# A change to a kernel

A Trainium2 kernel in raw Bass. Each change is traced through the code before it is run; then its result is given, and at the end why.

## The inputs

From the reference program:

~~~python
D_MODEL = 2048
BATCH = 1
SEQ = 256
DEPTH = 2
N_MIXERS = 2
POOL_WINDOWS = (2, 4, 8, 16)
N_POOL_GROUPS = 4
POOL_GROUP_DIM = D_MODEL // N_POOL_GROUPS
ATTN_PATTERNS = ((128, 1), (512, 4), (2048, 16))
N_ATTN_GROUPS = 3
HEAD_DIM = 128
N_SLOTS = 8
GROUP_WIDTH = N_SLOTS * HEAD_DIM
QKV_WIDTH = 3 * N_ATTN_GROUPS * GROUP_WIDTH
BLOCK = 128
N_TOTAL_HEADS = N_ATTN_GROUPS * N_SLOTS
D_FF = 4 * D_MODEL
LN_EPS = 1e-5
DEEPNORM_ALPHA = (2 * DEPTH) ** 0.25
DEEPNORM_BETA = (8 * DEPTH) ** -0.25
N_POOL_LAYERS = (DEPTH + 1) // 2
N_ATTN_LAYERS = DEPTH // 2
DEPTH_2 = 1
MIX_WIDTH = D_MODEL
SSM_WIDTH = MIX_WIDTH // 2
SSM_GROUP = 16
SSM_GROUPS = SSM_WIDTH // SSM_GROUP
SSM_STATE = 64
DT_MIN = 1e-3
DT_MAX = 1e-1
QK_NOPE_DIM = 128
QK_ROPE_DIM = 64
V_HEAD_DIM = 128
MLA_WIDTH = MIX_WIDTH - SSM_WIDTH
MLA_HEADS = MLA_WIDTH // V_HEAD_DIM
Q_LORA_RANK = D_MODEL // 4
KV_LORA_RANK = D_MODEL // 8
ROPE_THETA = 10000.0
Q_BLOCK = 128
CONV_WIDTH = 3
RMS_EPS = 1e-6
def setup_inputs(seed=0):
    out = dict(first_inputs(seed))
    for name, value in second_inputs(seed + 1).items():
        if name != "x":
            out[name + "_2"] = value
    return out
def setup_inputs(seed=0):
    import zlib
    import numpy as np
    out = dict(_drawn_inputs(seed))
    spreads = {}
    factors = {'attn_norm_w_2': 3.322,
     'ssm_lambda_re_2': 200.0,
     'ssm_lambda_im_2': 32.088,
     'ssm_log_dt_2': 35.856,
     'ssm_b_re_2': 44.576,
     'ssm_b_im_2': 45.088,
     'ssm_c_re_2': 44.448,
     'ssm_c_im_2': 44.68,
     'ssm_b_glu_2': 3.357}
    for name, (base, spread) in spreads.items():
        noise = np.random.default_rng([zlib.crc32(name.encode()), seed]).standard_normal(out[name].shape)
        drawn = base * np.exp(spread * noise) if base else spread * noise
        out[name] = __import__('jax').numpy.asarray(drawn.astype(out[name].dtype))
    for name, factor in factors.items():
        out[name] = (out[name] * factor).astype(out[name].dtype)
    return out
~~~

## The kernel

This version passes the check below. Parts that the changes do not touch are left out, as marked.

~~~python
from contextlib import ExitStack
import concourse.bass as bass
from concourse import mybir
F32 = mybir.dt.float32
F32R = mybir.dt.float32r
I32 = mybir.dt.int32
ALU = mybir.AluOpType
ACT = mybir.ActivationFunctionType
AX = mybir.AxisListType
P = 128
T = 256
D = 2048
DT = D // P
# ... lines 14 to 17 left out
CW = 2048
# ... lines 19 to 28 left out
PAD = 16
# ... lines 30 to 33 left out
SCAN_DVE = 12
# ... lines 35 to 66 left out
CONSTS = (("ident", P), ("causal", 384), ("slope", 24), ("twin", P),
          ("count", 4 * PAD), ("freq", 1), ("turns", 1), ("quarter", 1), ("right", 1), ("sign", 1), ("ln_eps", 1), ("rms_eps", 1), ("gated_eps", 1))
# ... lines 69 to 90 left out
X_PARTS = ((0, 2), (2, 4), (4, 8), (8, 12), (12, 16))
W_PARTS = ((0, 0, 1), (0, 1, 2), (0, 2, 3), (0, 3, 4), (1, 0, 2), (1, 2, 4), (2, 0, 2), (2, 2, 4), (3, 0, 2), (3, 2, 4))
ENDS = [n for n, (_, _, j1) in enumerate(W_PARTS) if j1 == 4]
INNER = {n: i for i, n in enumerate(n for n in range(len(W_PARTS)) if n not in ENDS)}
WITH_X = {0: 0, 2: 1, 4: 2, 6: 3, 8: 4}
# ... lines 96 to 112 left out
class Steps:
    def __init__(self, eng, sem):
        self.eng, self.sem, self.n, self.it, self.per = eng, sem, 0, None, 0
# ... lines 116 to 118 left out
    def settle(self):
        if self.it is None:
            self.eng.wait_ge(self.sem, self.n)
        else:
            self.eng.wait_ge(self.sem, self.it * self.per + self.n)
    def enter(self, it, per):
        self.it, self.per, self.start = it, per, self.n
    def leave(self, times):
        assert self.n - self.start == self.per, (self.n - self.start, self.per)
        self.it = None
        self.n = self.start + self.per * times
def build(nc, x_t, x_rows, gain_rows, weights, ssm_compact, ssm_skip, features, consts, dist_table, ssm_lam, positions, out):
    with ExitStack() as ctx:
        def sem(name):
            return ctx.enter_context(nc.semaphore(name))
# ... lines 134 to 170 left out
        x_in = at("x_in", 32, [P, DT, T])
# ... lines 172 to 184 left out
        u_pad = at("u_pad", 48, [P, 4, 4, PAD + T])
        pool_turns = at("pool_turns", 88, [P, 2, 512])
        win_a = at("win_a", 65, [P, 4, PAD + T])
        win_b = at("win_b", 69.25, [P, 4, PAD + T])
# ... lines 189 to 244 left out
        mla_hi = at("mla_hi", 73, [P, 8, T], F32R)
        mla_lo = at("mla_lo", 81, [P, 8, T], F32R)
        ps = ctx.enter_context(nc.psum_tensor("ps", [P, 8, 512], F32))
        drive_dram = nc.dram_tensor("drive_tables", (PAIRS, P, 2 * P), F32, kind="Internal").ap()
        read_dram = nc.dram_tensor("read_tables", (PAIRS, P, 3 * P), F32, kind="Internal").ap()
        def half(bank, h):
            return ps[:, bank, h * T:(h + 1) * T]
        def block_ps(b):
            return ps[:, 2 * b:2 * b + 2, :].rearrange("p b (h t) -> p (b h) t", t=T)
        def wait_used(eng, q, s=SLOTS - 1):
            eng.wait_ge(chunk_used, q * SLOTS + (SLOTS + s + 1))
        def up_quad(q0, g, per):
            return q0 if isinstance(g, int) and g == 0 else g * per + (q0 - 1)
        def m_buf(slot, a, b):
            return m_io[:, slot % 2, a:b, :].rearrange("p a t -> p (a t)")
        def fcol(name, i):
            return feat[:, bass.ds(FEAT[name] + i, 1)]
        def ccol(name, a=0, n=None, rows=P):
            n = dict(CONSTS)[name] - a if n is None else n
            return const[0:rows, CONST[name] + a:CONST[name] + a + n]
        landed = [sem(f"landed{i}") for i in range(SLOTS)]
# ... lines 266 to 272 stand in the diff
        tail_done, tok_var, tok_std, tok_xc, tok_turned, tok_y, x_scaled, row_used = (
            sem(n) for n in ("tail_done", "tok_var", "tok_std", "tok_xc", "tok_turned", "tok_y", "x_scaled", "row_used"))
        rows_landed = {n: sem("rows_landed_" + n) for n in ("mix0", "mlp0", "mix1", "mlp1", "final")}
        rows_biased, rows_squared, first_rstd = sem("rows_biased"), sem("rows_squared"), sem("first_rstd")
        block_free = sem("block_free")
        final_gained, final_rstd, final_scaled = sem("final_gained"), sem("final_rstd"), sem("final_scaled")
        down_free = sem("down_free")
        up_made, up_turned, up_moved = sem("up_made"), sem("up_turned"), sem("up_moved")
        rows_made, rows_staged, rows_turned = sem("rows_made"), sem("rows_staged"), sem("rows_turned")
        hidden_ready, hidden_hi, hidden_lo = sem("hidden_ready"), sem("hidden_hi"), sem("hidden_lo")
        conv_start, conv_done, sig_ready = sem("conv_start"), sem("conv_done"), sem("sig_ready")
        pad_ready, summed, pooled, pooled_hi, pooled_lo = (sem(n) for n in ("pad_ready", "summed", "pooled", "pooled_hi", "pooled_lo"))
        y_hi, y_lo, powers_ready = sem("y_hi"), sem("y_lo"), sem("powers_ready")
        norm_sq, norm_var, norm_std, norm_y, norm_hi, norm_lo = (
            sem(n) for n in ("norm_sq", "norm_var", "norm_std", "norm_y", "norm_hi", "norm_lo"))
        qk_made, qk_turned, qk_moved, v_ready = (sem(n) for n in ("qk_made", "qk_turned", "qk_moved", "v_ready"))
        scores_done, shift_ready, exp_done, prob_ready = sem("scores_done"), sem("shift_ready"), sem("exp_done"), sem("prob_ready")
        turned, turned_copied, head_done, head_hi, head_lo = (sem(n) for n in ("turned", "turned_copied", "head_done", "head_hi", "head_lo"))
        compact_landed, skip_landed, job_ready, job_turned, job_lags, job_copied, lags_copied, inner_ready, reads_stored, drive_stored, inner_stored = (
            sem(n) for n in ("compact_landed", "skip_landed", "job_ready", "job_turned", "job_lags", "job_copied", "lags_copied",
                             "inner_ready", "reads_stored", "drive_stored", "inner_stored"))
# ... lines 294 to 297 left out
            sem(n) for n in ("drive_done", "state_copied", "scan_done", "scan_rest_done", "y_done", "y_ready"))
        x_tail_free, mla_sq, mla_var, mla_root = sem("x_tail_free"), sem("mla_sq"), sem("mla_var"), sem("mla_root")
        ssm_sq, ssm_var, ssm_root, ssm_high, ssm_low, y_other = (sem(n) for n in ("ssm_sq", "ssm_var", "ssm_root", "ssm_high", "ssm_low", "y_other"))
        gelu_ready, gelu_hi_ready, gelu_lo_ready, glu_sig, gated = (
            sem(n) for n in ("gelu_ready", "gelu_hi_ready", "gelu_lo_ready", "glu_sig", "gated"))
        v_made, v_copied = sem("v_made"), sem("v_copied")
        m_q, m_q_copied, m_kv_copied, k_wave_ready, rope_done, rope_ready, m_score, m_shift, m_exp, m_prob, m_turned, m_pt, m_out, m_out_copied = (
            sem(n) for n in ("m_q", "m_q_copied", "m_kv_copied", "k_wave_ready", "rope_done", "rope_ready", "m_score", "m_shift", "m_exp", "m_prob",
                             "m_turned", "m_pt", "m_out", "m_out_copied"))
        act_steps, dve_steps, pool_steps = sem("act_steps"), sem("dve_steps"), sem("pool_steps")
        source = {"q": [(block_free, 2 + BLOCK["proj"] + 3)], "kv": [(block_free, 2 + BLOCK["proj"] + 4)]}
        def norm_tmp(name):
            return {"q": q_tmp, "kv": kv_tmp}[name][:]
        def norm_ps(name):
            return half({"q": 0, "kv": 1}[name], 0)
        def down_ps(nb):
            return ps[:, 4 + 2 * (nb % 2):6 + 2 * (nb % 2), :]
        def fill_bank(kind, nb):
            n = FILL[kind, nb]
            return 0 if n == 5 else 2 if n >= 6 and n % 2 == 0 else 6
        def rows_of(a, nb):
# ... lines 319 to 324 stand in the diff
        def scan_hop(eng, step, tmp, pairs, n, prev, cur, level, m):
            a, b = (tmp[:, i, 0:2 * n * m].rearrange("p (r s b) -> p r s b", r=2, s=n) for i in range(2))
            re = hop[:, level, 0:1, pairs].unsqueeze(3).to_broadcast([P, 2, n, m])
            cross = hop[:, level, 1:3, pairs].unsqueeze(3).to_broadcast([P, 2, n, m])
            step(eng.tensor_tensor(a, prev, re, ALU.mult))
            step(eng.tensor_tensor(b, prev[:, ::-1], cross, ALU.mult))
            step.settle()
            step(eng.tensor_tensor(a, a, b, ALU.add))
            step.settle()
            step(eng.tensor_tensor(cur, cur, a, ALU.add))
            step.settle()
        def scan_steps(eng, step, tmp, first, n, j0, j1):
            pairs = slice(first, first + n)
            sv = scan_view(pairs)
            for j in range(j0, j1):
                scan_hop(eng, step, tmp, pairs, n, sv[:, :, :, j - 1], sv[:, :, :, j], 0, 8)
        def scan_levels(eng, step, tmp, first, n):
            pairs = slice(first, first + n)
            ends = scan_view(pairs)[:, :, :, ROUND - 1]
            for level in range(3):
                d = 1 << level
                scan_hop(eng, step, tmp, pairs, n, ends[:, :, :, 0:8 - d], ends[:, :, :, d:8], 1 + level, 8 - d)
        def scan_carry(eng, step, tmp, first, n):
# ... lines 348 to 350 left out
            for r, (pa, pb, o) in enumerate(((pow_re, pow_im, ALU.subtract), (pow_im, pow_re, ALU.add))):
                tgt = sv[:, r, :, 0:m, 1:8]
                step(eng.tensor_tensor(fa, pa[:, pairs, 0:m].unsqueeze(3).to_broadcast(shape),
                                       sv[:, 0, :, m, 0:m].unsqueeze(2).to_broadcast(shape), ALU.mult))
                step(eng.tensor_tensor(fb, pb[:, pairs, 0:m].unsqueeze(3).to_broadcast(shape),
                                       sv[:, 1, :, m, 0:m].unsqueeze(2).to_broadcast(shape), ALU.mult))
                step.settle()
                step(eng.tensor_tensor(tgt, tgt, fa, ALU.add))
                step.settle()
                step(eng.tensor_tensor(tgt, tgt, fb, o))
                step.settle()
        def scan_shift(eng, step, first, n):
            pairs = slice(first, first + n)
            step(eng.memset(state[:, :, pairs, 0:1], 0.0))
            step(eng.tensor_copy(state[:, :, pairs, 1:8], state[:, :, pairs, 8 * ROUND:8 * ROUND + 7]))
            step.settle()
        def times(eng, step, tmp, re, nim, re0, nim0, f_re, f_im, f_nim):
            for out_, fa, fb in ((re, f_re, f_im), (nim, f_nim, f_re)):
                step(eng.tensor_tensor(out_, re0, fa, ALU.mult))
                step(eng.tensor_tensor(tmp, nim0, fb, ALU.mult))
                step.settle()
                step(eng.tensor_tensor(out_, out_, tmp, ALU.add))
                step.settle()
        def copy_y(op, hf, n, rest, low=None):
            a, k = n // 4, n % 4
            banks, tiles = (slice(4, 6), slice(0, 4)) if hf == 0 else (slice(6, 7), slice(4, 6)) if (rest if low is None else low) else (slice(7, 8), slice(6, 8))
            src = ps[32 * k:32 * k + 32, banks, :].rearrange("p n (c a x) -> p (n c) a x", c=2, a=4)[:, :, a].rearrange(
                "p c (j b) -> p c j b", j=ROUND)
            dst = y_mix[32 * a:32 * a + 32, tiles, :].rearrange("p c (b j k) -> p c k j b", j=ROUND, k=STEP)[:, :, k]
            return op(dst, src, *rest)
        @block.sync
        def _(sp):
            def load(q, s, width=CW):
# ... lines 384 to 400 stand in the diff
                    for s in range(SLOTS):
                        load(q, s, widths[s])
            def load_row(name):
                sp.dma_start(row[name][:], gain_rows[ROWS[name]].partition_broadcast(P)).then_inc(rows_landed[name[:-2]], 16)
            load_quads(1, 2)
            sp.dma_start(const[:], consts).then_inc(const_landed, 16)
            load_quads(2, 3)
            sp.dma_start(feat[:], features).then_inc(feat_landed, 16)
            sp.dma_start(lam[:], ssm_lam).then_inc(lam_landed, 16)
            sp.dma_start(pos_i, positions.partition_broadcast(P)).then_inc(lam_landed, 16)
            sp.dma_start(dist[:].rearrange("p g c -> p (g c)"), dist_table).then_inc(dist_landed, 16)
            sp.dma_start(resid[:], x_rows.rearrange("(a p) c -> p a c", p=P)).then_inc(resid_landed, 16)
            load_quads(3, QUAD["mlp0"] + 2)
            sp.wait_ge(y_lo, 4)
            wait_used(sp, QUAD["pool_group"])
            load_row("mix0_g")
            load_row("mix0_b")
            load_quads(QUAD["mlp0"] + 2, QUAD["attn"] + 2)
            sp.wait_ge(drive_stored, 16 + 16 * JOBS)
            sp.wait_ge(reads_stored, 32 + 32 * JOBS)
            sp.wait_ge(inner_stored, 16 + 16 * JOBS)
            load_row("mlp0_g")
            load_quads(QUAD["attn"] + 2, QUAD["attn"] + 6)
            sp.wait_ge(row_used, 1)
            load_row("mlp0_b")
            load_quads(QUAD["attn"] + 6, QUAD["mlp1"] + 2)
            wait_used(sp, QUAD["attn_out"] + 1)
# ... lines 428 to 432 left out
            def load_drive(b):
                sp.dma_start(drive_tab[:, b % 3], drive_dram[8 * b:8 * b + 8].rearrange("n p c -> p n c")
                             .rearrange("p n (r c) -> p n r c", r=2)).then_inc(drive_landed[b % 3], 16)
            def load_read(hf):
                sp.dma_start(read_tab[:], read_dram[16 * hf:16 * hf + 16].rearrange("n p c -> p n c")
# ... lines 438 to 442 left out
            sp.wait_ge(norm_lo, LO0["attn2"] + 8)
# ... lines 444 to 446 left out
            sp.wait_ge(drive_done, 2)
            load_drive(3)
            load_mixer(10, 15)
            sp.wait_ge(drive_done, 8)
            load_read(0)
            load_mixer(15, 18)
            sp.wait_ge(y_done, 1)
# ... lines 454 to 456 left out
            sp.wait_ge(norm_lo, LO0["ffn2"] + 8)
# ... lines 458 to 460 left out
            for h in range(2):
                c = slice(1024 * h, 1024 * h + 1024)
                sp.wait_ge(tok_y, 2 * h + 2)
                sp.dma_start(ov[:, 0, c], out_rows[:, 0, c]).then_inc(out_landed, 16)
            for nb in (1, 3):
                c = slice(512 * nb, 512 * nb + 512)
                sp.wait_ge(tok_y, 4 + nb // 2 + 1)
                sp.dma_start(ov[:, 1, c], out_rows[:, 1, c]).then_inc(out_landed, 16)
            sp.wait_ge(out_landed, 96)
        @block.scalar
        def _(act):
            step = Steps(act, act_steps)
            def hi1(q, s, width=CW):
                act.wait_ge(landed[s], q * 16 + 16)
                act.wait_ge(chunk_used, q * SLOTS + (s + 1))
                act.activation(whi[:, s, 0:width], raw[:, s, 0:width], ACT.Copy).then_inc(hi_ready, 1)
            def hi4(q, widths=(CW,) * 4):
                for s in range(SLOTS):
                    hi1(q, s, widths[s])
# ... lines 480 to 493 left out
            def norm_high(name, dst_hi):
# ... lines 495 to 498 left out
                for p in range(PIECES[k]):
                    act.wait_ge(norm_y, t0 + p + 1)
                    act.activation(dst_hi[:, p * w:p * w + w, :], y[:, p * w:p * w + w, :], ACT.Copy).then_inc(norm_hi, 1)
# ... lines 502 to 504 left out
            def x_piece(name, y, tt, p):
# ... lines 506 to 510 left out
                for i in range(4):
                    k = 4 * p + i
                    o, turned_x = y[:, p, i, :], ps[:, TURNED_IN[name][tt][p], i * P:i * P + P]
                    if bias is None:
                        ins = act.activation(o, turned_x, ACT.Copy, scale=fcol(gain, g0 + k))
# ... lines 516 to 519 left out
                act.activation(xhi[:, 4 * p:4 * p + 4, tt * P:tt * P + P], y[:, p], ACT.Copy).then_inc(norm_hi, 1)
            def stage(tt):
# ... lines 522 to 525 left out
                act.activation(staged[:, tt, :], ps[:, ROWED_IN["attn2"] + tt, :], ACT.Copy).then_inc(rows_staged, 1)
            def move_up(b, dst, turns, func):
                act.wait_ge(up_turned, b * 2 + 2)
                for i in range(4):
                    for j in range(4):
                        src = turns[32 * i:32 * i + 32].rearrange("p t (k q c) -> p q t k c", q=4, c=32)[:, j]
                        to = dst[32 * j:32 * j + 32].rearrange("p k (t i c) -> p i t k c", t=2, c=32)[:, i]
                        ins = act.activation(to, src, func)
# ... lines 534 to 561 left out
            def table_out(j, last=False):
# ... lines 563 to 572 left out
                for i in range(STEP):
                    rows = slice(32 * i, 32 * i + 32)
                    ins = act.activation(lag_out[rows, :, 32 * i:P], ps[rows, 3, 0:256].rearrange("p (e c) -> p e c", e=2)[:, :, 0:P - 32 * i],
                                         ACT.Copy)
# ... lines 577 to 579 left out
                if last:
                    ins = act.activation(drive_out[:].rearrange("p e r c -> p (e r c)"), ps[:, 2, :], ACT.Copy)
                else:
                    for i in range(4):
                        for k in range(STEP):
                            ins = act.activation(drive_out[32 * k:32 * k + 32, :, :, 32 * i:32 * i + 32].rearrange("p e r c -> p (e r) c"),
                                                 drive_turns[32 * i:32 * i + 32, :, k, :], ACT.Copy)
# ... lines 587 to 592 left out
            def mlp(name, tables=False):
# ... lines 594 to 600 left out
                def split(g, last=False):
# ... lines 602 to 604 left out
                    act.activation(last_hi[:] if last else hid_hi[:], hid[:], ACT.Copy).then_inc(hidden_hi, 1)
                hi4(q0 + 1)
                activate(0)
                split(0)
                with act.Fori(0, n - 2) as g:
                    hi4(g * 2 + (q0 + 2))
# ... lines 611 to 618 left out
                hi4(q0 + 2 * n - 2)
                activate(n - 1)
                split(n - 1, True)
                for s in range(SLOTS):
                    if tables and s == 2:
                        table_out(n - 2)
                    hi1(q0 + 2 * n - 1, s)
                if tables:
                    inner_store(n - 2)
                    row_sqrt(name, 0, "ln_eps")
                    table_out(JOBS - 1, True)
                    inner_store(n - 1)
            def x_high(n):
                k0, k1 = X_PARTS[n]
                act.wait_ge(x_landed[n], 16)
                act.activation(xhi[:, k0:k1, :], x_in[:, k0:k1, :], ACT.Copy).then_inc(x_hi_ready, 1)
            def part_high(n):
                s, j0, j1 = W_PARTS[n]
                c = slice(512 * j0, 512 * j1)
                act.wait_ge(landed[s] if n in ENDS else piece_landed[INNER[n]], 16)
                act.activation(whi[:, s, c], raw[:, s, c], ACT.Copy).then_inc(hi_ready if n in ENDS else piece_hi, 1)
            for n in range(len(W_PARTS)):
# ... lines 641 to 660 stand in the diff
                    wait_used(act, QUAD["pool_group"], g - 3)
                act.activation(pool_hi[g % 3][:], win_a[:, :, PAD:PAD + T] if (4 - g) % 2 else win_b[:, :, PAD:PAD + T],
                               ACT.Copy).then_inc(pooled_hi, 1)
            def mixed_high(g):
                grp = 3 - g
# ... lines 666 to 684 stand in the diff
            hi1(g0, 0)
            hi1(g0, 1)
            pooled_high(2)
# ... lines 688 to 693 stand in the diff
            mixed_high(0)
            mixed_high(1)
            mixed_high(2)
            mixed_high(3)
            act.wait_ge(lam_landed, 32)
            act.activation(par[:, 0, :], lam[:, 2, :], ACT.Exp).then_inc(trig_ready, 1)
            hi4(QUAD["pool_out"] + 1)
            act.wait_ge(angles_ready, 1)
            act.activation(par[:, 1, :], par[:, 1, :], ACT.Exp).then_inc(trig_ready, 1)
            act.wait_ge(angles_ready, 3)
            act.activation(par[:, 2, :], par[:, 2, :], ACT.Sin)
            act.activation(par[:, 3, :], par[:, 3, :], ACT.Sin).then_inc(trig_ready, 1)
            hi4(QUAD["pool_out"] + 2)
            act.wait_ge(angles_ready, 4)
            act.activation(rope_wave[:], rope_wave[:], ACT.Sin, scale=ccol("sign")).then_inc(trig_ready, 1)
            hi4(QUAD["pool_out"] + 3)
            act.wait_ge(const_landed, 16)
            act.wait_ge(feat_landed, 16)
            tail("mix0", "ln_eps", y_x, QUAD["mlp0"])
            mlp("mlp0", True)
            tail("mlp0", "ln_eps", y_x, QUAD["attn"])
            def copy_v(b):
                n, bank = 4 * VALUES[b] % V_SLOTS, 2 * (b % 2)
                wait_used(act, QUAD["attn"] + b)
                act.activation(v_rows[:, n:n + 4].rearrange("p n t d -> p t n d"), ps[:, bank:bank + 2, :].rearrange("p t (n d) -> p t n d", d=HD),
                               ACT.Copy).then_inc(v_ready, 1)
            def move_qk(b):
# ... lines 721 to 726 left out
                for a in range(4):
                    for j in range(4):
                        part = qk_turns[32 * a:32 * a + 32].rearrange("p t (k q c) -> p q t k c", q=4, c=32)[:, j]
                        to = dst[32 * j:32 * j + 32].rearrange("p k (t i c) -> p i t k c", t=2, c=32)[:, a]
                        ins = act.activation(to, part, ACT.Copy)
                ins.then_inc(qk_moved, 1)
            def copy_turned(h):
                act.wait_ge(turned, h + 1)
                act.activation(prob_t[:], ps[:, 4:7, 0:384], ACT.Copy).then_inc(turned_copied, 1)
            def copy_head(h):
                act.wait_ge(head_done, h + 1)
                act.activation(heads_hi[:, bass.ds(h, 1), :].rearrange("p a t -> p (a t)"), half(7, 0), ACT.Copy).then_inc(head_hi, 1)
# ... lines 739 to 821 left out
            for nb in range(4):
                act.activation(row_block(xn, 0, nb), row_block(resid, 0, nb), ACT.Copy, scale=row_rstd[:, 0:1]).then_inc(tok_xc, 1)
# ... lines 824 to 839 left out
            def copy_u(b):
# ... lines 841 to 844 left out
                for a in range(4):
                    for k in range(STEP):
                        src = block_ps(b)[32 * a:32 * a + 32].rearrange("p c (b j k) -> p c k j b", j=ROUND, k=STEP)[:, :, k]
                        dst = u_step[32 * k:32 * k + 32, 16 * b + a:16 * b + 16:4, :].rearrange("p c (j b) -> p c j b", j=ROUND)
                        ins = act.activation(dst, src, ACT.Copy)
                ins.then_inc(block_free, 1)
            def copy_in(b):
                wait_used(act, *PLACE["proj", 4 * b + 3 if b < 3 else 14])
                n = 4 if b == 2 else 3
                act.activation(mix_in[:, 4 * b - 8:4 * b - 8 + n, :], block_ps(b % 2)[:, 0:n, :], ACT.Copy).then_inc(block_free, 1)
            def copy_state(i):
                act.wait_ge(drive_done, i + 1)
                act.activation(state[:, :, 4 * i:4 * i + 4, ROUND:], ps[:, 4 + i % 4, :].rearrange("p (e r c) -> p r e c", e=4, r=2),
                               ACT.Copy).then_inc(state_copied, 1)
            def y_copies(hf, n0, n1, last, func=ACT.Copy):
# ... lines 860 to 896 left out
            def copy_q(h):
                act.wait_ge(m_q, h + 1)
                act.activation(m_buf(h, 0, 1), half(0, 0), ACT.Copy).then_inc(m_q_copied, 1)
            def copy_kv(h):
                wait_used(act, *PLACE["mla", h])
                act.activation(m_buf(h, 2, 3), half(1, 0), ACT.Copy).then_inc(m_kv_copied, 1)
            def copy_v_all(i):
# ... lines 904 to 907 left out
                act.activation(v_all[i][:], ps[:, V_BANKS[i], :], ACT.Copy).then_inc(v_copied, 1)
# ... lines 909 to 914 left out
            def copy_turned_mla(h):
                act.wait_ge(m_turned, h + 1)
                act.activation(m_turned_buf[:, 0:384], ps[:, 3, 0:384], ACT.Copy).then_inc(m_pt, 1)
            def copy_out(h):
                act.wait_ge(m_out, h + 1)
                act.activation(mla_out[:, h, :], half(4, 0), ACT.Copy).then_inc(m_out_copied, 1)
# ... lines 921 to 923 left out
            def gelu_high(hf):
                act.wait_ge(gelu_ready, hf + 1)
                act.wait_ge(y_ready, hf + 1)
                act.activation(gelu_hi[:, 4 * hf:4 * hf + 4, :], y_mix[:, 4 * hf:4 * hf + 4, :], ACT.Copy).then_inc(gelu_hi_ready, 1)
# ... lines 928 to 933 left out
            def gated_high(i):
                act.wait_ge(gated, i + 1)
                for k in range(2 * i, 2 * i + 2):
                    ins = act.activation(ssm_hi[:, k, :], y_mix[:, k, :], ACT.Copy, scale=fcol("ssm_out_norm_w_2", k))
                ins.then_inc(ssm_high, 1)
            def mla_high(h):
# ... lines 940 to 942 left out
                act.activation(mla_hi[:, h, :], mla_out[:, h, :], ACT.Copy, scale=fcol("mla_out_norm_w_2", h)).then_inc(norm_hi, 1)
# ... lines 944 to 1010 left out
            def conv_first(g, half_):
                if not (isinstance(g, int) and g == 0):
                    act.wait_ge(conv_done, g * 2 + (half_ - 1))
                move_up(g * 2 + (UP["ffn"] + half_), up_sum[:, half_], pair_turns[half_], ACT.Copy)
# ... lines 1015 to 1024 left out
            def ffn_split(g, last=False):
# ... lines 1026 to 1028 left out
                act.activation(end_hi[:] if last else hid_hi[:], hid[:], ACT.Copy).then_inc(hidden_hi, 1)
# ... lines 1030 to 1044 left out
            hi4(q0 + 1)
            group(0, q0 + 2)
            with act.Fori(0, n - 2) as g:
                group(g + 1, g * 3 + (q0 + 4))
                hi4(g * 3 + (q0 + 6))
# ... lines 1050 to 1054 left out
            for nb in (0, 2):
                o = row_block(out_rows, 1, nb)
                act.activation(o, o, ACT.Copy, scale=row_rstd[:, 1:2]).then_inc(final_scaled, 1)
# ... lines 1058 to 1062 left out
        def _(dve):
            step = Steps(dve, dve_steps)
            def lo1(q, s, width=CW):
                dve.wait_ge(hi_ready, q * SLOTS + (s + 1))
                dve.tensor_tensor(wlo[:, s, 0:width], raw[:, s, 0:width], whi[:, s, 0:width].bitcast(F32),
                                  ALU.subtract).then_inc(lo_ready, 1)
# ... lines 1069 to 1261 left out
            dve.memset(win_a[:, :, 0:PAD], 0.0)
            dve.memset(win_b[:, :, 0:PAD], 0.0)
            dve.memset(u_pad[:, :, :, 0:PAD].rearrange("p a n t -> p (a n) t"), 0.0).then_inc(pad_ready, 1)
            def op(out_, a, b_, o):
                step(dve.tensor_tensor(out_, a, b_, o))
                step.settle()
# ... lines 1268 to 1282 left out
                ts(out_, out_, right, None, ALU.add)
                ts(out_, out_, 3.1415925, -3.1415925, ALU.min, ALU.max)
            def x_low_first(n):
                k0, k1 = X_PARTS[n]
                dve.wait_ge(x_hi_ready, n + 1)
                dve.tensor_tensor(xlo[:, k0:k1, :], x_in[:, k0:k1, :], xhi[:, k0:k1, :].bitcast(F32), ALU.subtract).then_inc(x_lo_ready, 1)
            def part_low(n):
                s, j0, j1 = W_PARTS[n]
                c = slice(512 * j0, 512 * j1)
                if n in ENDS:
                    dve.wait_ge(hi_ready, s + 1)
                else:
                    dve.wait_ge(piece_hi, INNER[n] + 1)
                dve.tensor_tensor(wlo[:, s, c], raw[:, s, c], whi[:, s, c].bitcast(F32),
                                  ALU.subtract).then_inc(lo_ready if n in ENDS else piece_lo, 1)
            def turn_u(b):
                if b:
                    dve.wait_ge(block_free, 2 + b)
                for tt in range(2):
                    if tt == 0:
                        dve.wait_ge(pool_made, b + 1)
# ... lines 1304 to 1317 stand in the diff
            n_re, den, a_im = (par[:, i, :] for i in (4, 5, 6))
            tmp = par[:, 0, :]
            def first_angles():
                dve.wait_ge(trig_ready, 1)
                op(par[:, 1, :], lr, dt, ALU.mult)
                dve.sem_inc(angles_ready, 1)
                op(par[:, 4, :], li, dt, ALU.mult)
                reduce_angle(par[:, 2, :], par[:, 4, :], par[:, 5, :], 1.0 / TWO_PI, 0.0, 0.0)
                dve.sem_inc(angles_ready, 1)
                reduce_angle(par[:, 3, :], par[:, 4, :], par[:, 5, :], 1.0 / TWO_PI, 0.25, TWO_PI / 4)
                dve.sem_inc(angles_ready, 1)
            def parameters():
                dve.wait_ge(trig_ready, 3)
                op(a_re, par[:, 1, :], par[:, 3, :], ALU.mult)
                op(a_im, par[:, 1, :], par[:, 2, :], ALU.mult)
                step(dve.tensor_scalar(n_re, a_re, 1.0, None, ALU.subtract))
                step.settle()
                op(den, lr, lr, ALU.mult)
                op(tmp, li, li, ALU.mult)
                op(den, den, tmp, ALU.add)
                op(z_re, n_re, lr, ALU.mult)
# ... lines 1339 to 1362 left out
            def pooled_mean(g):
                dve.wait_ge(summed, g + 1)
                res = (win_a if (4 - g) % 2 else win_b)[:, :, PAD:PAD + T]
                dve.scalar_tensor_tensor(out=res, in0=res, scalar=1.0 / POOL_WINDOWS[3 - g], in1=u_pad[:, g, :, PAD:PAD + T],
                                         op0=ALU.mult, op1=ALU.subtract).then_inc(pooled, 1)
            def pooled_low(g):
                dve.wait_ge(pooled_hi, g + 1)
                res = win_a if (4 - g) % 2 else win_b
                dve.tensor_tensor(pool_lo[g % 3][:], res[:, :, PAD:PAD + T], pool_hi[g % 3][:].bitcast(F32),
                                  ALU.subtract).then_inc(pooled_lo, 1)
            def mixed_out(g):
                grp = 3 - g
                b = BLOCK["pool_group"] + g
                wait_used(dve, QUAD["pool_group"], g)
                for nt in range(4):
                    ins = dve.tensor_scalar(u_pad[:, g, nt, PAD:PAD + T], block_ps(b % 2)[:, nt, :],
                                            fcol("pool_scale", 4 * grp + nt), None, ALU.mult)
                ins.then_inc(block_free, 1)
            def mixed_low(g):
                grp = 3 - g
                dve.wait_ge(y_hi, g + 1)
                dve.tensor_tensor(xlo[:, 4 * grp:4 * grp + 4, :], u_pad[:, g, :, PAD:PAD + T],
                                  xhi[:, 4 * grp:4 * grp + 4, :].bitcast(F32), ALU.subtract).then_inc(y_lo, 1)
                lo1(QUAD["pool_out"], g)
            g0 = QUAD["pool_group"]
# ... lines 1388 to 1413 stand in the diff
            mixed_low(1)
            mixed_out(2)
            mixed_low(2)
            mixed_out(3)
            mixed_low(3)
            dve.wait_ge(resid_ready, 2)
            q, u = QUAD["pool_out"], UNITS["pool_out"]
            b_glu = feat[:, FEAT["ssm_b_glu_2"]:FEAT["ssm_b_glu_2"] + 8]
            step(dve.tensor_scalar(b_glu, b_glu, 0.5, None, ALU.mult))
            first_angles()
            for nb in range(3):
                lo4(q + nb + 1)
                if nb == 0:
                    rope_angles()
                    reduce_angle(rope_wave[:], rope_angle, rope_tmp, ccol("turns"), ccol("quarter"), ccol("right"))
                    dve.sem_inc(angles_ready, 1)
                elif nb == 1:
                    parameters()
                    step(dve.memset(c_pow[:, 0, 0, :], 1.0))
                    step(dve.memset(c_pow[:, 2, 0, :], 0.0))
# ... lines 1434 to 1612 left out
            def wave_k():
                dve.wait_ge(trig_ready, 4)
                dve.wait_ge(block_free, 2 + BLOCK["proj"] + 4)
# ... lines 1616 to 1846 left out
                add_half(1, nb, 4 + nb, down_free, base + 4 + nb + 1)
                if nb == 0:
                    finish_first()
                else:
                    gain_last(nb - 1)
            close_stats(1, True)
            gain_last(3)
            dve.wait_ge(final_gained, 4)
            dve.wait_ge(tok_std, TOKEN["final", 1] + 1)
            dve.reciprocal(row_rstd[:, 1:2], row_std[:, 1:2]).then_inc(final_rstd, 1)
            dve.wait_ge(final_rstd, 1)
            for nb in (1, 3):
                o = row_block(out_rows, 1, nb)
                dve.tensor_scalar(o, o, row_rstd[:, 1:2], None, ALU.mult).then_inc(tok_y, 1)
        @block.gpsimd
        def _(pool):
            step = Steps(pool, pool_steps)
            pool.wait_ge(pad_ready, 1)
            pool.wait_ge(const_landed, 16)
            for g in range(4):
# ... lines 1867 to 1872 stand in the diff
                    pool.wait_ge(pooled_lo, min(g, 2))
                n = 0
                while shift < w:
                    dst = bufs[n % 2]
                    step(pool.tensor_tensor(dst[:, :, PAD:PAD + T], src[:, :, PAD:PAD + T],
                                            src[:, :, PAD - shift:PAD - shift + T], ALU.add))
                    step.settle()
                    src, shift, n = dst, shift * 2, n + 1
                assert (src is win_a) == ((4 - g) % 2 == 1)
                head = src[:, :, PAD:2 * PAD]
                pool.tensor_tensor(head, head, ccol("count", PAD * grp, PAD).unsqueeze(1).to_broadcast([P, 4, PAD]),
                                   ALU.mult).then_inc(summed, 1)
            wait_used(pool, QUAD["pool_group"], 2)
            for t in (b_wide, c_wide, b_four):
                step(pool.memset(t[:].rearrange("p e r k c -> p (e r k c)"), 0.0))
            step(pool.memset(lag_out[:].rearrange("p e c -> p (e c)"), 0.0))
            pool.sem_inc(inner_stored, 16)
            pool.sem_inc(drive_stored, 16)
            pool.sem_inc(reads_stored, 32)
            pool.sem_inc(job_copied, 1)
# ... lines 1893 to 1896 left out
            with pool.Fori(0, JOBS) as j:
# ... lines 1898 to 1901 left out
                for e in range(2):
                    tile = bass.ds(j * 2 + e, 1)
                    def product(first, table, n, both, wide):
# ... lines 1905 to 1912 left out
                        for g in range(2):
                            rows = slice(64 * g, 64 * g + 64)
                            step(pool.tensor_tensor(wide[rows, e, :, :, 16 * g:16 * g + 16], a[rows], b[rows], ALU.add))
                            if not both:
                                same = [64, 2, STEP, 16]
                                step(pool.tensor_tensor(b_four[rows, e, :, :, 16 * g:16 * g + 16], a[rows, :, STEP - 1:STEP, :].to_broadcast(same),
                                                        b[rows, :, STEP - 1:STEP, :].to_broadcast(same), ALU.add))
# ... lines 1920 to 1949 left out
            rest = 16 - SCAN_DVE
            for hf in range(2):
                first = 16 * hf + SCAN_DVE
                pool.wait_ge(state_copied, 4 * hf + 4)
                scan_steps(pool, step, rest_tmp, first, rest, 1, ROUND)
                scan_levels(pool, step, rest_tmp, first, rest)
                for s0 in range(0, rest, 2):
                    scan_carry(pool, step, rest_tmp, first + s0, 2)
                scan_shift(pool, step, first, rest)
# ... lines 1959 to 1980 left out
        def _(pe):
            pe.sem_inc(chunk_used, SLOTS)
            pe.sem_inc(block_free, 2)
# ... lines 1984 to 2157 left out
            def mlp(name, other, tables=False):
                q0, h0, n, u0 = QUAD[name], HIDDEN[name], FF // HID, UP[name]
                def rest(g):
# ... lines 2161 to 2176 left out
                with pe.Fori(0, n - 2) as g:
                    rest(g)
                    up_rows(g * 2 + (q0 + 3), 0, g * 2 + (2 * u0 + 4))
                rest(n - 2)
# ... lines 2181 to 2184 left out
            for n, (s, j0, j1) in enumerate(W_PARTS):
                pieces = [(tt, j) for tt in range(2) for j in range(j0, j1)]
                if n in WITH_X:
                    pe.wait_ge(x_hi_ready, WITH_X[n] + 1)
                if n in ENDS:
                    pe.wait_ge(hi_ready, s + 1)
                else:
                    pe.wait_ge(piece_hi, INNER[n] + 1)
                for tt, j in pieces:
                    pe.matmul(ps[:, tt, :], xhi[:, 4 * s + j, tt * P:tt * P + P], whi[:, s, 512 * j:512 * j + 512], start=s + j == 0, stop=False)
                if n in WITH_X:
                    pe.wait_ge(x_lo_ready, WITH_X[n] + 1)
# ... lines 2197 to 2200 left out
                else:
                    pe.wait_ge(piece_lo, INNER[n] + 1)
                for tt, j in pieces:
                    ins = pe.matmul(ps[:, tt, :], xhi[:, 4 * s + j, tt * P:tt * P + P], wlo[:, s, 512 * j:512 * j + 512], start=False, stop=s + j == 6)
                    if tt == 0 and s + j == 6:
                        ins.then_inc(pool_made, 1)
                if n in ENDS:
                    ins.then_inc(chunk_used, 1)
            for b in range(1, 4):
                if b >= 2:
                    pe.wait_ge(pool_turned, 2 * b - 2)
                for s in range(SLOTS):
                    chunk(b, s)
                    for tt in range(2):
                        ins = rows_tile(ps[:, 2 * (b % 2) + tt, :], s, tt, range(4 * s, 4 * s + 4), xhi, xlo, s == 0, s == 3)
                        if tt == 0 and s == 3:
                            ins.then_inc(pool_made, 1)
                    ins.then_inc(chunk_used, 1)
            for g in range(4):
                b = BLOCK["pool_group"] + g
                pe.wait_ge(pooled_lo, g + 1)
                if g < 2:
                    pe.wait_ge(pool_turned, 2 * g + 6)
                else:
                    pe.wait_ge(block_free, b + 1)
# ... lines 2226 to 2245 left out
            pe.wait_ge(block_free, 2 + BLOCK["proj"])
# ... lines 2247 to 2381 left out
            def drive(b):
                pe.wait_ge(block_free, 2 + n0 + b // 2 + 1)
# ... lines 2384 to 2408 left out
            def proj_tile(i):
                if i % 4 == 0:
                    pe.wait_ge(block_free, n0 + i // 4 + 1)
# ... lines 2412 to 2501 left out
            def out_rows_tile(kind, i, tt):
                hi, lo = (ssm_hi, ssm_lo) if kind == "out_ssm" else (mla_hi, mla_lo)
                k0 = 4 * (i % 2)
                return rows_tile(ps[:, fill_bank(kind, i // 2) + tt, :], PLACE[kind, i][1], tt, range(k0, k0 + 4), hi, lo, i % 2 == 0, i % 2 == 1)
# ... lines 2506 to 2591 left out
            pe.wait_ge(block_free, b0 + 1)
# ... lines 2593 to 2599 left out
def shape_constants():
# ... lines 2601 to 2618 left out
    put("count", np.broadcast_to(np.concatenate([w / np.minimum(np.arange(1, PAD + 1), w) for w in POOL_WINDOWS]), (P, 4 * PAD)))
# ... lines 2620 to 2630 left out
def pack_weights(i):
# ... lines 2632 to 2635 left out
    def rows(w):
        return w.reshape(-1, 4, P, w.shape[1] // 512, 512).transpose(0, 3, 2, 1, 4).reshape(-1, P, CW)
    def mlp(up, down):
        u, d = blocks(up).reshape(-1, 4, P, CW), rows(down).reshape(-1, 4, P, CW)
# ... lines 2640 to 2643 left out
    def ffn(up, down):
        u, d = blocks(up).reshape(2, -1, 4, P, CW), rows(down).reshape(-1, 4, P, CW)
# ... lines 2646 to 2653 left out
    parts = [blocks(i["pool_w_in"][0]).reshape(4, 4, P, CW)[::-1].reshape(-1, P, CW),
             np.concatenate([rows(i["pool_w_group"][0, 3 - g]) for g in range(4)]),
# ... lines 2656 to 2673 left out
    chunks = {"proj": np.concatenate([rows(w[:, 0:512]), columns(w[:, 512:1792]), columns(np.concatenate([w[:, 1792:1856], w[:, 1824:1856], w[:, 1792:1824]], axis=1))]), "mla": mla,
# ... lines 2675 to 2678 left out
def pack_ssm(i):
    import numpy as np
    compact, skip = np.zeros((P, PAIRS, 4, 16), np.float32), np.zeros((PAIRS, STEP, 32, STEP, 32), np.float32)
    for n, part in enumerate(("re", "im")):
        b, c = i[f"ssm_b_{part}_2"][0].reshape(PAIRS, P, 16), i[f"ssm_c_{part}_2"][0].transpose(0, 2, 1).reshape(PAIRS, P, 16)
# ... lines 2684 to 2690 left out
def kernel(**inputs):
# ... lines 2692 to 2699 left out
    arrays = {
        "x_t": i["x"][0].T.reshape(4, 4, P, T).transpose(0, 2, 1, 3).reshape(4, P, 4 * T),
# ... lines 2702 to 2720 left out
~~~

## The check

Each version is built for the chip and then run in the instruction-level simulator with its race detector on. The run must end, and the outputs must be finite and agree with the reference within bounds. A version can fail by a data race, a semaphore race, a deadlock, NaN or inf, wrong values, a read of memory that it has not written, or a refusal by the build. The simulator fills memory that was never written with NaN and refuses most reads of bytes that still belong to an earlier tile.

## Change 1, to the kernel above

~~~diff
--- before.py
+++ after.py
@@ -266,7 +266,8 @@
         hi_ready, lo_ready, chunk_used = sem("hi_ready"), sem("lo_ready"), sem("chunk_used")
         x_landed = [sem(f"x_landed{i}") for i in range(len(X_PARTS))]
         piece_landed = [sem(f"piece_landed{i}") for i in range(6)]
-        piece_hi, piece_lo, pool_made, pool_turned = sem("piece_hi"), sem("piece_lo"), sem("pool_made"), sem("pool_turned")
+        piece_hi, piece_lo, pool_made, pool_turned, half_placed = (
+            sem(n) for n in ("piece_hi", "piece_lo", "pool_made", "pool_turned", "half_placed"))
         const_landed, feat_landed, dist_landed, lam_landed, out_landed = sem("const_landed"), sem("feat_landed"), sem("dist_landed"), sem("lam_landed"), sem("out_landed")
         ones_ready = sem("ones_ready")
         x_hi_ready, x_lo_ready, resid_landed, resid_ready = sem("x_hi_ready"), sem("x_lo_ready"), sem("resid_landed"), sem("resid_ready")
@@ -319,6 +320,18 @@
             return a[:, :, 512 * nb:512 * nb + 512]
         def row_block(a, tt, nb):
             return a[:, tt, 512 * nb:512 * nb + 512]
+        def load_x(eng, n):
+            k0, k1 = X_PARTS[n]
+            a, b = (k % 4 * T for k in (k0, k1 - 1))
+            eng.dma_start(x_in[:, k0:k1, :], x_t[k0 // 4, :, a:b + T].rearrange("p (n t) -> p n t", t=T)).then_inc(x_landed[n], 16)
+        def place_squares(op, b, rows, rest):
+            u = u_pad[:, b, :, PAD:PAD + T]
+            for i in rows:
+                for j in range(4):
+                    part = pool_turns[32 * i:32 * i + 32].rearrange("p t (k q c) -> p q t k c", q=4, c=32)[:, j]
+                    to = u[32 * j:32 * j + 32].rearrange("p k (t i c) -> p i t k c", t=2, c=32)[:, i]
+                    ins = op(to, part, *rest)
+            return ins
         block = ctx.enter_context(nc.Block())
         def scan_view(pairs):
             return state[:, :, pairs, ROUND:].rearrange("p r s (j b) -> p r s j b", b=8)
@@ -384,17 +397,18 @@
                 sp.wait_ge(lo_ready, q * SLOTS + (s + 1))
                 sp.dma_start(raw[:, s, 0:width],
                              weights[bass.ds(q * SLOTS + s, 1), :, 0:width].rearrange("a p c -> p (a c)")).then_inc(landed[s], 16)
-            def load_x(n):
-                k0, k1 = X_PARTS[n]
-                a, b = (k % 4 * T for k in (k0, k1 - 1))
-                sp.dma_start(x_in[:, k0:k1, :], x_t[k0 // 4, :, a:b + T].rearrange("p (n t) -> p n t", t=T)).then_inc(x_landed[n], 16)
             def load_part(n):
                 s, j0, j1 = W_PARTS[n]
                 c = slice(512 * j0, 512 * j1)
                 sp.dma_start(raw[:, s, c], weights[s, :, c]).then_inc(landed[s] if n in ENDS else piece_landed[INNER[n]], 16)
-            for n in range(len(W_PARTS)):
+            load_x(sp, 0)
+            load_part(0)
+            load_x(sp, 1)
+            for n in range(1, 4):
+                load_part(n)
+            for n in range(4, len(W_PARTS)):
                 if n in WITH_X:
-                    load_x(WITH_X[n])
+                    load_x(sp, WITH_X[n])
                 load_part(n)
             def load_quads(q0, q1, widths=(CW,) * 4):
                 with sp.Fori(q0, q1) as q:
@@ -641,20 +655,13 @@
                 if n in WITH_X:
                     x_high(WITH_X[n])
                 part_high(n)
-            hi4(1)
             def scale_resid(tt):
                 act.wait_ge(resid_landed, 16)
                 act.mul(resid[:, tt, :], resid[:, tt, :], ALPHA).then_inc(resid_ready, 1)
             act.wait_ge(pad_ready, 1)
             def place_u(b):
                 act.wait_ge(pool_turned, 2 * b + 2)
-                u = u_pad[:, b, :, PAD:PAD + T]
-                for i in range(4):
-                    for j in range(4):
-                        part = pool_turns[32 * i:32 * i + 32].rearrange("p t (k q c) -> p q t k c", q=4, c=32)[:, j]
-                        to = u[32 * j:32 * j + 32].rearrange("p k (t i c) -> p i t k c", t=2, c=32)[:, i]
-                        ins = act.activation(to, part, ACT.Copy)
-                ins.then_inc(block_free, 1)
+                place_squares(act.activation, b, range(2) if b == 3 else range(4), (ACT.Copy,)).then_inc(block_free, 1)
             def pooled_high(g):
                 act.wait_ge(pooled, g + 1)
                 if g >= 3:
@@ -666,19 +673,21 @@
                 act.wait_ge(block_free, 2 + BLOCK["pool_group"] + g + 1)
                 act.activation(xhi[:, 4 * grp:4 * grp + 4, :], u_pad[:, g, :, PAD:PAD + T], ACT.Copy).then_inc(y_hi, 1)
                 hi1(QUAD["pool_out"], g)
+            for s in range(3):
+                hi1(1, s)
             place_u(0)
-            hi1(2, 0)
-            hi1(2, 1)
+            hi1(1, 3)
+            for s in range(3):
+                hi1(2, s)
             pooled_high(0)
-            hi1(2, 2)
             hi1(2, 3)
             place_u(1)
-            for tt in range(2):
-                scale_resid(tt)
+            scale_resid(0)
             hi1(3, 0)
             hi1(3, 1)
+            scale_resid(1)
+            hi1(3, 2)
             pooled_high(1)
-            hi1(3, 2)
             hi1(3, 3)
             place_u(2)
             g0 = QUAD["pool_group"]
@@ -688,6 +697,7 @@
             hi1(g0, 2)
             place_u(3)
             hi1(g0, 3)
+            act.wait_ge(half_placed, 1)
             act.wait_ge(block_free, 6)
             load_compact(0)
             pooled_high(3)
@@ -1304,14 +1314,18 @@
                     else:
                         wait_used(dve, b)
                     dve.transpose(pool_turns[:, tt, :], ps[:, 2 * (b % 2) + tt, :]).then_inc(pool_turned, 1)
+                if b == 3:
+                    dve.wait_ge(pool_turned, 8)
+                    place_squares(dve.tensor_copy, b, range(2, 4), ()).then_inc(half_placed, 1)
             for n in range(len(W_PARTS)):
                 if n in WITH_X:
                     x_low_first(WITH_X[n])
                 part_low(n)
             lr, li, dt = lam[:, 0, :], lam[:, 1, :], par[:, 0, :]
-            for s in range(3):
-                lo1(1, s)
+            lo1(1, 0)
+            lo1(1, 1)
             turn_u(0)
+            lo1(1, 2)
             lo1(1, 3)
             lo1(2, 0)
             a_re, na_im, z_re, nz_im, z_im = c_pow[:, 0, 1, :], c_pow[:, 2, 1, :], *(z_pow[:, i, STEP - 1, :] for i in range(3))
@@ -1388,26 +1402,26 @@
             lo1(2, 1)
             pooled_mean(0)
             lo1(2, 2)
+            turn_u(1)
             pooled_low(0)
-            turn_u(1)
             lo1(2, 3)
             lo1(3, 0)
             lo1(3, 1)
             pooled_mean(1)
             lo1(3, 2)
+            turn_u(2)
             pooled_low(1)
-            turn_u(2)
             lo1(3, 3)
             lo1(g0, 0)
             lo1(g0, 1)
             pooled_mean(2)
+            pooled_low(2)
             lo1(g0, 2)
-            pooled_low(2)
             turn_u(3)
+            dve.wait_ge(feat_landed, 16)
+            mixed_out(0)
+            pooled_mean(3)
             lo1(g0, 3)
-            dve.wait_ge(feat_landed, 16)
-            pooled_mean(3)
-            mixed_out(0)
             pooled_low(3)
             mixed_low(0)
             mixed_out(1)
@@ -1867,6 +1881,8 @@
                 grp = 3 - g
                 w = POOL_WINDOWS[grp]
                 pool.wait_ge(block_free, 2 + g + 1)
+                if g == 3:
+                    pool.wait_ge(half_placed, 1)
                 src, shift = u_pad[:, g], 1
                 bufs = (win_a, win_b)
                 if g >= 1:
~~~

### Trace

1. The hunks in order.
- A semaphore `half_placed` is added.
- `load_x(eng, n)` moves out of the sync block, and `place_squares(op, b, rows, rest)` is added. It reads `pool_turns` and writes `u_pad[:, b]`.
- Sync: the first x and weight loads are reordered.
- Scalar: `hi4(1)` is split into three `hi1`, `place_u(0)` and `hi1(1, 3)`. `place_u(3)` keeps only `range(2)` of the source rows. `hi1`, `scale_resid` and `pooled_high` calls move.
- Scalar: `act.wait_ge(half_placed, 1)` comes before the wait on `block_free` 6.
- Vector: `turn_u(3)` waits for `pool_turned` 8, copies rows 2 and 3, and increments `half_placed`.
- Vector: `turn_u(0)` now precedes `lo1(1, 2)`, `turn_u(1)` and `turn_u(2)` precede `pooled_low(0)` and `pooled_low(1)`, `pooled_low(2)` comes earlier, and `mixed_out(0)` comes before `pooled_mean(3)`.
- GpSimd: at g == 3 a wait on `half_placed` 1 is added.

2. Sync loads. Before: x0, part 0, part 1, x1, part 2, part 3, then x2 with part 4. After: x0, part 0, x1, parts 1 to 3, then the loop from 4 (x2 at 4, x3 at 6, x4 at 8). Each of the five x parts and ten weight parts is issued once, to the same slices and with its own semaphore targets. `load_x` needs `x_in` and `x_landed`, both defined above it. This closes.

3. First trips, `hi`/`lo` against `turn_u(0)`. `hi1(1, 2)` waits for `chunk_used >= 1*4 + 3 = 7`, which is the initial 4 plus slots 0 to 2 of quad 0. `turn_u(0)` waits for `pool_made >= 1` and for quad 0 used, which depend on the `W_PARTS` work only. `place_u(0)` waits for `pool_turned` 2. DVE reaches `turn_u(0)` after `lo1(1, 1)`, which needs `hi_ready` 6, and ACT has issued that. `lo1(1, 2)` needs `hi_ready` 7, issued before `place_u(0)`; `lo1(1, 3)` needs 8, issued after it. No cycle.

4. Middle trips. DVE: `lo1(2, 1)`, `pooled_mean(0)`, `lo1(2, 2)`, `turn_u(1)`, `pooled_low(0)`. ACT: `hi1(2, 0..2)`, `pooled_high(0)`, `hi1(2, 3)`, `place_u(1)`. `lo1(2, 2)` needs the `hi1(2, 2)` that now stands before `pooled_high(0)`. `turn_u(1)` needs `block_free` 3 (`place_u(0)`) and quad 1 used, whose low halves are all issued. For block 2, `hi1(3, 2)` precedes `pooled_high(1)`, DVE has `lo1(3, 2)` before `turn_u(2)`, and `turn_u(2)` needs `block_free` 4 from `place_u(1)`, earlier on ACT. PE waits for `pool_turned` 2 and 4 at b = 2 and 3. These run through.

5. The split of block 3. Source rows 64 to 127 go to DVE and rows 0 to 63 to ACT. For one i, the destination is column chunk i of every `(t i c)`, so the two engines write disjoint columns of `u_pad[:, 3]`. The operands are fp32 in SBUF with 32-partition starts, and `tensor_copy(to, part)` has the order out, in. DVE waits for `pool_turned` 8, so its own two transposes have landed; the Trainium skill's Vector engine page says the drain alone does not make a same-engine read after write safe, and this wait supplies the order. The split itself is sound.

6. Who increments `block_free` now? Up to a count of 10, PE adds 2, `place_u(0..3)` on ACT brings 3, 4, 5, 6, and `mixed_out(g)` on DVE adds one each. Two waits for 6 exist: `act.wait_ge(block_free, 6)`, after ACT's own `place_u(3)`, and `pool.wait_ge(block_free, 2 + g + 1)` with g = 3 on GpSimd. The latter is meant to mean that `place_u(3)` has finished.

7. Before the change, did anything order `mixed_out(0)` after `place_u(3)`? Yes: `pooled_mean(3)` stood first and waits for `summed` 4. The fourth `summed` increment comes from GpSimd g = 3, which waits for `block_free` 6. So `place_u(3)` came before the first DVE increment.

8. After the change, DVE runs `turn_u(3)`, `dve.wait_ge(feat_landed, 16)`, `mixed_out(0)`, `pooled_mean(3)`. `mixed_out(0)` waits only for `wait_used(dve, QUAD["pool_group"], 0)`. On PE, group 0 waits for `pooled_lo >= 1` and `pool_turned >= 6`, which are the transposes of blocks 0 to 2, and for its weight chunk, whose `lo1(g0, 0)` was issued long before. None of these comes from `place_u(3)`. Lines 2226 to 2245 of PE are left out, but the printed condition for g < 2 uses `pool_turned` rather than `block_free`.

9. Could `turn_u(3)` itself supply the order? It waits for `block_free` 2 + 3 = 5, which is `place_u(2)`, and then for `pool_turned` 8. `place_u(3)` starts from the same `pool_turned` 8 on ACT, after `hi1(g0, 2)`. DVE signals nothing that depends on ACT's copies of block 3. ACT's eight activations and DVE's eight copies plus `mixed_out(0)` are therefore unordered.

10. Values on the possible schedule: `block_free` is 5 after `place_u(2)`. DVE finishes its squares (`half_placed` 1), then `mixed_out(0)` raises `block_free` to 6 while ACT still copies rows 0 to 63. GpSimd's wait for 6 passes, and so does its wait for `half_placed`. It then reads `u_pad[:, 3]`, whose ACT half is not ordered before the read. On the other schedule `place_u(3)` makes 6 and `mixed_out(0)` makes 7. One wait is thus met by either of two increments.

11. Do the other waits hold? `mixed_high(0)` waits for 2 + 4 + 0 + 1 = 7, and PE g = 2 waits for 7; both increments are then in, so 7 is sound. The ACT wait for 6 follows ACT's own placing in program order, and `half_placed` covers DVE's half. Later `mixed_out(1)` follows `pooled_mean(3)` on DVE, so it is ordered. Only the wait for 6 on GpSimd is ambiguous.

12. Remaining places: `mixed_out(0)` writes `u_pad[:, 0]`, read last by GpSimd g = 0 and `pooled_mean(0)`, both before it through `summed` 1 and `pooled`/`pooled_hi`/`pooled_lo`. `pooled_mean(3)` uses `win_a` and `u_pad[:, 3]`, distinct from it. At g = 3, w = 2 takes one step, into `win_a` only, whose previous user, g = 1, is released by `pooled_lo` 2.

13. Weighing: no cycle and no illegal operand shows. The fault is the `block_free` value 6, which unordered increments from ACT and DVE can each supply to GpSimd's wait. The unordered read of `u_pad[:, 3]` follows from that same wait. The ambiguity of the increments exists on any schedule, while stale data depends on timing, so the forecast is a semaphore race, with the data race second.

Verdict before the run: it fails with a semaphore race (chance of passing: 7 in 100).

### Result

The version failed with a semaphore race.

~~~text
SemaphoreRace: DVE (I-3171) increments semaphore 149:block_free from 6 to 7 and is not ordered after Activation (I-755)'s wait for it >= 6, which can be met by Activation (I-749) (incremented it to 6) and also by this update: on hardware the wait may pass after either.
~~~

## Trying a fix

Steps 8 to 10 find the unordered increments of `block_free`, but step 11 clears the wait that the message names, `act.wait_ge(block_free, 6)`. PE adds 2 and `place_u(0)` to `place_u(3)` raise the count to 6, the last being I-749. `mixed_out(0)` on DVE takes it from 6 to 7 in this run, but nothing makes it follow `place_u(3)`, so it could supply the 6. Moving it ahead of `pooled_mean(3)` lost the order that `summed` 4 gave. The wait for 6 on GpSimd at g == 3 has the same fault. One repair is to order DVE's first increment after `place_u(3)`. A wait for 6 on DVE before `mixed_out(0)` mends both waits and keeps the new order of calls.

~~~diff
--- before.py
+++ after.py
@@ -1420,4 +1420,5 @@
             turn_u(3)
             dve.wait_ge(feat_landed, 16)
+            dve.wait_ge(block_free, 6)
             mixed_out(0)
             pooled_mean(3)
~~~

The increment to 7 now follows all increments that either wait for 6 counts, so neither wait is ambiguous. The new wait closes no visible cycle: `place_u(3)` needs `pool_turned` 8 from the earlier `turn_u(3)`, and `hi1(g0, 2)` and `pooled_high(2)` before it need only earlier DVE work. Counts stay the same. The remaining risk is a fault in the moved calls that the first message hid, or one resting on left-out lines; it looks small. Chance of passing: 89 in 100.

The patched version passed the check.

The patch cures the fault: the run confirms that one wait on DVE is enough in the simulator (the patched version was not run on a chip). It gives up the overlap of `mixed_out(0)` with ACT's half of block 3. The forecast's "need only earlier DVE work" is false: `hi1(g0, 2)` also waits for `landed[s]` from a load and `chunk_used` from PE. No run tested the change's other hunks alone.

## Why change 1 failed

The settled rule: an increment that a `>=` wait did not count is safe when ordered after the wait, or after the increments that the wait counted. Before the change `summed` 4, which GpSimd gives after its own wait for 6, supplied the second order.

A chip could be harmed (not run): GpSimd's wait for 6 could pass while ACT still writes its half of `u_pad[:, 3]`. What ACT's own wait protects lies around `load_compact(0)`, whose body is left out.

The trace in hindsight. Steps 7 to 10 decided it: the lost order through `summed` 4, then two unordered ways to reach 6.

Step 11 is false: "Only the wait for 6 on GpSimd is ambiguous". The message names ACT's wait for 6, although it follows `place_u(3)` in program order. Step 13 repeats this by naming GpSimd's wait alone. Step 11 also gives a wrong reason for `mixed_out(1)`: following `pooled_mean(3)` does not order it, because `summed` 4 rests on GpSimd's ambiguous wait for 6. It is ordered by `pooled_low(3)`, which waits for `pooled_hi` 4 from `pooled_high(3)`, after `place_u(3)` and the wait for 6 on ACT.

Step 12 is false in "whose previous user, g = 1": at g = 2, w = 4 takes shifts 1 and 2, into `win_a` and then `win_b`, so g = 2 is the previous user; it stands earlier on GpSimd, with `step.settle()`.

The data race on `u_pad[:, 3]` was not reported; in the patched version the count of 6 again includes `place_u(3)`, so GpSimd's wait covers ACT's half. Step 8 leaned partly on left-out PE lines; the message bears out its missing order.

To carry over. When a consumer's increment of a shared counter is moved ahead of a wait that indirectly ordered it after another engine's increment, recheck every wait on the values in between, including waits on the engine that makes the earlier increment.
